# A change to a kernel

A Trainium2 kernel in Tile for eight cores. Each change is traced through the code before it is run; then its result is given, and at the end why.

## The inputs

From the reference program:

~~~python
D_MODEL = 1024
BATCH = 1
SEQ = 512
DEPTH = 1
GRID_W = 64
CTX_LEN = 256
N_MIXERS = 2
RMS_EPS = 1e-6
HG_HEADS = 8
HG_KDIM = D_MODEL // HG_HEADS
HG_VDIM = D_MODEL // HG_HEADS
HG_CHUNK = 64
N_HG = (DEPTH + N_MIXERS - 1) // N_MIXERS
S5_GROUP = 16
S5_GROUPS = D_MODEL // S5_GROUP
S5_STATE = 64
S5_EIG_MAX = -1e-4
S5_DT_MIN = 1e-3
S5_DT_MAX = 1e-1
N_S5 = DEPTH // N_MIXERS
N_EXPERTS = 32
TOP_K = 4
D_FF = D_MODEL
SWIGLU_ALPHA = 1.702
SWIGLU_LIMIT = 7.0
MOE_BLOCK = 128
kernel_name = "hybrid_hgrn2_s5_moe_prefix_dit"
F32 = jnp.float32
_drawn_inputs = setup_float32
def setup_float32(seed: int = 0) -> dict:
    key = jax.random.key(0)
    keys = iter(jax.random.split(key, 40))
    def normal(shape, scale):
        return jax.random.normal(next(keys), shape, F32) * scale
    def gain(shape):
        return 1.0 + normal(shape, 0.02)
    d, g, p, gc = D_MODEL, S5_GROUPS, S5_STATE, S5_GROUP
    n_idx = jnp.arange(p, dtype=F32)
    return {
        "x": normal((BATCH, SEQ, d), 1.0),
        "c": normal((BATCH, d), 1.0),
        "ctx": normal((BATCH, CTX_LEN, d), 1.0),
        "c_ctx": normal((d,), 1.0),
        "mod_w": normal((DEPTH, d, 6 * d), d ** -0.5),
        "mod_b": normal((DEPTH, 6 * d), 0.02),
        "norm1_g": gain((DEPTH, d)),
        "norm2_g": gain((DEPTH, d)),
        "hg_w_in": normal((N_HG, d, 5 * d), d ** -0.5),
        "hg_lb_logits": normal((N_HG + 1, 2, d), 0.1),
        "hg_norm_g": gain((N_HG, d)),
        "hg_w_out": normal((N_HG, d, d), d ** -0.5),
        "s5_a_re": -0.5 + normal((N_S5, 2, g, p), 0.01),
        "s5_a_im": math.pi * n_idx + normal((N_S5, 2, g, p), 0.01),
        "s5_log_dt": jax.random.uniform(next(keys), (N_S5, 2, g), F32, math.log(S5_DT_MIN), math.log(S5_DT_MAX)),
        "s5_b_re": normal((N_S5, g, p, gc), (2 * gc) ** -0.5),
        "s5_b_im": normal((N_S5, g, p, gc), (2 * gc) ** -0.5),
        "s5_c_re": normal((N_S5, 2, g, gc, p), p ** -0.5),
        "s5_c_im": normal((N_S5, 2, g, gc, p), p ** -0.5),
        "s5_d": normal((N_S5, d), 1.0),
        "s5_w_glu": normal((N_S5, d, 2 * d), d ** -0.5),
        "s5_b_glu": normal((N_S5, 2 * d), 0.02),
        "router_w": normal((DEPTH, d, N_EXPERTS), d ** -0.5),
        "router_b": normal((DEPTH, N_EXPERTS), 0.01),
        "moe_w1": normal((DEPTH, N_EXPERTS, d, 2 * D_FF), d ** -0.5),
        "moe_b1": normal((DEPTH, N_EXPERTS, 2 * D_FF), 0.02),
        "moe_w2": normal((DEPTH, N_EXPERTS, D_FF, d), D_FF ** -0.5),
        "moe_b2": normal((DEPTH, N_EXPERTS, d), 0.02),
        "final_g": gain((d,)),
    }
def setup_float32(seed=0):
    import zlib
    import numpy as np
    out = dict(_drawn_inputs(seed))
    spreads = {}
    factors = {'ctx': 3.467,
     'hg_lb_logits': 5.943,
     'router_b': 2.955,
     'moe_b1': 6.654,
     'moe_b2': 8.0,
     'final_g': 2.726}
    for name, (base, spread) in spreads.items():
        noise = np.random.default_rng([zlib.crc32(name.encode()), seed]).standard_normal(out[name].shape)
        drawn = base * np.exp(spread * noise) if base else spread * noise
        out[name] = jnp.asarray(drawn.astype(out[name].dtype))
    for name, factor in factors.items():
        out[name] = (out[name] * factor).astype(out[name].dtype)
    return out
def setup_inputs():
    return {k: jnp.asarray(v).astype(jnp.bfloat16) for k, v in setup_float32(0).items()}
~~~

## The kernel

This version passes the check below. Parts that the changes do not touch are left out, as marked.

~~~python
from concourse import mybir
import concourse.bass as bass
BF = mybir.dt.bfloat16
F32 = mybir.dt.float32
I32 = mybir.dt.int32
ALU = mybir.AluOpType
ACT = mybir.ActivationFunctionType
AX = mybir.AxisListType
ET = mybir.EngineType
G8 = [list(range(8))]
EPS = 1e-6
def input_shard_spec():
    ab = ("core_a", "core_b")
    abh = ("core_a", "core_b", "hbm")
    return {
        "mod_w": (None, None, abh),
        "mod_b": (None, abh),
        "moe_w1": (None, ab, None, None),
        "moe_b1": (None, ab, None),
        "moe_w2": (None, ab, "hbm", None),
    }
def kernel(tc, ins, outs):
    nc = tc.nc
    V, S, P, T = nc.vector, nc.scalar, nc.gpsimd, nc.tensor
    pid = nc.partition_id()
    half = pid % 2
    ftab = nc.dram_tensor("ftab", [512, 1024], BF, kind="Internal")
    ytab = nc.dram_tensor("ytab", [640, 1024], BF, kind="Internal")
    def coll(dst, src, after=None, **kw):
        with tc.collective(replica_groups=G8, shared_outs=[dst], sems=1) as cc:
            inc = cc.remote_dma_broadcast_einops(dst, src, remote_sem=cc.sems[0], **kw)
            if after is not None:
                after()
            cc.wait_inc(cc.sems[0], inc, acquire=[dst])
    def bc(ap, shape):
        return ap.to_broadcast(shape)
    with tc.sbuf_pool(name="const", bufs=1) as cp, \
# ... lines 38 to 40 left out
        def ps(dt=F32):
            return pp.tile([128, 512 if dt == F32 else 1024], dt, name="ps", tag="ps")
        def warm(n, p=None):
            p = p or ps()
            for _ in range(n):
                T.matmul(p[:], lhsT=ones_m[:], rhs=zb[:].to_broadcast([128, 512]), start=True, stop=True)
        W1, W2 = {}, {}
        def alloc_expert(e, pool):
            W1[e] = pool.tile([128, 8, 2, 512], BF, name=f"w1_{e}", tag="w1")
            W2[e] = pool.tile([128, 4, 1024], BF, name=f"w2_{e}", tag="w2")
        def load_pieces(e, i0=0, i1=12):
            src = ins["moe_w1"][0, e].rearrange("(k p) (g c) -> p k g c", p=128, g=2)
            src2 = ins["moe_w2"][0, e].rearrange("(k p) n -> p k n", p=128)
            for i in range(i0, i1):
                if i < 8:
                    k, g = (i % 4) * 2, i // 4
                    nc.sync.dma_start(out=W1[e][:, k:k + 2, g, :],
                                      in_=src[:, k:k + 2, g, bass.ds(half * 512, 512)])
                else:
                    nc.sync.dma_start(out=W2[e][:, i - 8, :], in_=src2[:, i - 8, :])
        def load_expert(e, pool):
            alloc_expert(e, pool)
            load_pieces(e)
        ones_m = cp.tile([128, 128], BF, name="ones_m")
        V.memset(ones_m[:], 1.0)
        zb = cp.tile([128, 1], BF, name="zb")
        V.memset(zb[:], 0.0)
        epsc = cp.tile([128, 1], F32, name="epsc")
        V.memset(epsc[:], EPS)
        ident = cp.tile([128, 128], BF, name="ident")
        P.affine_select(out=ident[:], in_=ones_m[:], pattern=[[-1, 128]], compare_op=ALU.is_equal,
                        fill=0.0, base=0, channel_multiplier=1)
        identf = cp.tile([128, 128], F32, name="identf")
        P.tensor_copy(identf[:], ident[:])
        vecb = cp.tile([128, 16], F32, name="vecb")
        vecc = cp.tile([128, 5], F32, name="vecc")
        n1g, n2g, hng = vecb[:, 0:8], vecb[:, 8:16], vecc[:, 0:1]
        mods = cp.tile([128, 8, 12], F32, name="mods")
# ... lines 79 to 81 left out
        b2 = cp.tile([32, 1024], BF, name="b2")
        b1t = cp.tile([128, 2, 512], BF, name="b1t")
        fgr = cp.tile([128, 512], BF, name="fgr")
        tri = cp.tile([128, 128], BF, name="tri")
        iod = cp.tile([128, 256], BF, name="iod")
        sel16 = cp.tile([128, 16], BF, name="sel16")
        sele = cp.tile([128, 8, 128], BF, name="sele")
        rc = cp.tile([128, 4, 8, 5], BF, name="rc")
        basep = cp.tile([128, 1], F32, name="basep")
        negm = cp.tile([128, 1], F32, name="negm")
        pairm = cp.tile([128, 2, 64], F32, name="pairm")
        selt = cp.tile([128, 4, 64], BF, name="selt")
        htok = cp.tile([128, 512], F32, name="htok")
        g2r = cp.tile([128, 512], F32, name="g2r")
        wT = cp.tile([32, 64], BF, name="wT")
        wd = cp.tile([64, 4, 2, 8], F32, name="wd")
        wo = cp.tile([128, 4, 8], F32, name="wo")
        def col(ap, n):
            return ap.to_broadcast([128, n])
        with tc.sbuf_pool(name="front", bufs=1) as fp:
            r8 = lambda ap: ap.rearrange("(k p) -> k p", p=128)
            zt = fp.tile([128, 1024], BF, name="zt")
            V.memset(zt[:], 0.0)
            V.memset(b1t[:], 0.0)
            stga = fp.tile([22, 128], BF, name="stga")
            stgb = fp.tile([16, 128], BF, name="stgb")
            stgc = fp.tile([5, 128], BF, name="stgc")
# ... lines 109 to 111 left out
            modw = fp.tile([128, 8, 768], BF, name="modw", tag="modw")
# ... lines 113 to 115 left out
            xr = fp.tile([128, 6, 1024], BF, name="xr", tag="xr")
# ... lines 117 to 125 left out
            at = [fp.tile([128, 12], F32, name=f"at{d}") for d in range(2)]
            smask = [fp.tile([128, 12, 64], BF, name=f"smask{d}") for d in range(2)]
# ... lines 128 to 131 left out
            sel = fp.tile([128, 8, 16], BF, name="sel")
# ... lines 133 to 152 left out
            def sigmoid(dst, zc, tmp):
                S.activation(tmp, zc, ACT.Exp, scale=-1.0)
                S.activation(tmp, tmp, ACT.Ln, bias=1.0)
                S.activation(dst, tmp, ACT.Exp, scale=-1.0)
# ... lines 157 to 160 left out
            veca = fp.tile([128, 22], F32, name="veca")
            V.tensor_copy(veca[:], vps[:, 0:22])
            cc_ = fp.tile([128, 16], F32, name="cc_")
            V.tensor_scalar(out=cc_[:], in0=veca[:, 0:16], scalar1=-80.0, scalar2=None, op0=ALU.max)
            sg_c = fp.tile([128, 16], F32, name="sg_c")
            sigmoid(sg_c[:], cc_[:], cc_[:])
            sc_b = fp.tile([128, 4, 8], BF, name="sc_b")
# ... lines 168 to 176 left out
            mod_mine = fp.tile([128, 6, 2], F32, name="mod_mine")
# ... lines 178 to 181 left out
            win = fp.tile([128, 8, 5, 128], BF, name="win")
# ... lines 183 to 190 left out
            xo = fp.tile([64, 1024], BF, name="xo")
            nc.sync.dma_start(out=xo[:], in_=ins["x"][0, bass.ds(pid * 64, 64), :])
            wout = fp.tile([128, 8, 1024], BF, name="wout")
# ... lines 194 to 196 left out
            rwb = fp.tile([128, 8, 32], BF, name="rwb")
            nc.sync.dma_start(out=rwb[:], in_=ins["router_w"][0].rearrange("(k p) e -> p k e", p=128))
            rbb = fp.tile([64, 32], BF, name="rbb")
# ... lines 200 to 213 left out
            ssq = fp.tile([128, 6], F32, name="ssq")
            rst = fp.tile([128, 6], F32, name="rst")
# ... lines 216 to 218 left out
            Rb = fp.tile([128, 768], F32, name="Rb", tag="Rb")
            def x_tile(t):
                for k in range(8):
                    o = xpl[k // 2][:, (k % 2) * 512 + t * 128:(k % 2) * 512 + t * 128 + 128] if t < 4 else \
                        xpc[k // 4][:, (k % 4) * 256 + (t - 4) * 128:(k % 4) * 256 + (t - 4) * 128 + 128]
                    T.transpose(o, xr[:, t, k * 128:(k + 1) * 128], ident[:])
                if t in (1, 3):
                    junkv = fp.tile([128, 1024], BF, name="junkv", tag="junkv")
                    V.scalar_tensor_tensor(out=junkv[:], in0=xr[:, t, :], scalar=1.0, in1=xr[:, t, :], op0=ALU.mult,
                                           op1=ALU.mult, accum_out=ssq[:, t:t + 1])
                else:
                    junk = fp.tile([128, 1024], BF, name="junk", tag="sqx")
                    S.activation(junk[:], xr[:, t, :], ACT.Square, accum_out=ssq[:, t:t + 1])
            def rstd_rows(t0, t1):
                S.activation(rst[:, t0:t1], ssq[:, t0:t1], ACT.Ln, scale=1.0 / 1024, bias=epsc[:])
                S.activation(rst[:, t0:t1], rst[:, t0:t1], ACT.Exp, scale=-0.5)
                rp_ = ps()
                for t in range(t0, t1):
                    T.matmul(rp_[:, (t - t0) * 128:(t - t0 + 1) * 128], lhsT=col(rst[:, t:t + 1], 128), rhs=identf[:],
                             start=True, stop=True)
                S.activation(Rb[:, t0 * 128:t1 * 128], rp_[:, 0:(t1 - t0) * 128], ACT.Copy)
# ... lines 240 to 245 left out
            s1 = fp.tile([128, 8, 2], F32, name="s1")
# ... lines 247 to 249 left out
            shb = fp.tile([128, 8, 2, 2], BF, name="shb")
            V.tensor_copy(shb[:, :, 0, :], sh1)
            V.tensor_tensor(out=shb[:, :, 1, :], in0=sh1, in1=shb[:, :, 0, :], op=ALU.subtract)
            s2 = fp.tile([128, 8], F32, name="s2")
            V.scalar_tensor_tensor(out=s2[:], in0=sc2, scalar=1.0, in1=n2g, op0=ALU.add, op1=ALU.mult)
            xT = fp.tile([128, 8, 768], BF, name="xT")
            tmpc = fp.tile([128, 8, 256], F32, name="tmpc", tag="modw")
# ... lines 257 to 259 left out
            bia = fp.tile([128, 5, 2], F32, name="bia")
            def bias_mm(g0, g1_):
                bps = ps()
                for g in range(g0, g1_):
                    for k in range(8):
                        T.matmul(bps[:, (g - g0) * 4:(g - g0) * 4 + 4], lhsT=win[:, k, g, :],
                                 rhs=shb[:, k].rearrange("p a b -> p (a b)"), start=(k == 0), stop=(k == 7))
                return bps
            def bias_ev(bps, g0, g1_):
                bpv = bps[:, 0:(g1_ - g0) * 4].rearrange("p (g a b) -> p g a b", a=2, b=2)
                V.tensor_copy(bia[:, g0:g1_], bpv[:, :, 0])
                V.tensor_tensor(out=bia[:, g0:g1_], in0=bia[:, g0:g1_], in1=bpv[:, :, 1], op=ALU.add)
            def proj(g, lo, hi):
                p = ps()
                for k in range(8):
                    T.matmul(p[:, 0:hi - lo], lhsT=win[:, k, g, :], rhs=xT[:, k, lo:hi], start=(k == 0), stop=(k == 7))
                return p
            def clampz(dst, p, g, a, n):
                V.tensor_scalar(out=dst, in0=p[:, 0:n], scalar1=bia[:, g, a:a + 1], scalar2=-80.0, op0=ALU.add, op1=ALU.max)
            zc = [fp.tile([128, 768], F32, name=f"zc{d}") for d in range(2)]
            zq = fp.tile([128, 512], F32, name="zq", tag="zq")
            zg = fp.tile([128, 512], F32, name="zg", tag="zt")
            sgm = [fp.tile([128, 768], F32, name=f"sgm{d}") for d in range(2)]
            lf = zc
            kk = [fp.tile([128, 768], BF, name=f"kk{d}") for d in range(2)]
            qp = [fp.tile([128, 512], BF, name=f"qp{d}") for d in range(2)]
            kp = [fp.tile([128, 768], BF, name=f"kp{d}") for d in range(2)]
            kpT = [fp.tile([128, 6, 128], BF, name=f"kpT{d}") for d in range(2)]
            Aall = [fp.tile([128, 12], F32, name=f"A{d}") for d in range(2)]
            ee = [fp.tile([128, 768], BF, name=f"ee{d}") for d in range(2)]
            eq = [fp.tile([128, 512], BF, name=f"eq{d}") for d in range(2)]
            orders = [[8, 9, 10, 11] + list(range(8)), [11, 10, 9, 8] + list(range(7, -1, -1))]
            bdl = fp.tile([128, 4, 768], F32, name="bdl", tag="xr")
            ref, lst = (31, 32), (63, 0)
            def gate_act(d, lo=0, hi=768):
                z = zc[d][:, lo:hi]
                sigmoid(sgm[d][:, lo:hi], z, z)
                S.activation(z, sgm[d][:, lo:hi], ACT.Ln, scale=omb[:, d:d + 1], bias=lb[:, d:d + 1])
                P.tensor_scalar(out=kk[d][:, lo:hi], in0=sgm[d][:, lo:hi], scalar1=nomb[:, d:d + 1],
                                scalar2=omb[:, d:d + 1], op0=ALU.mult, op1=ALU.add)
            def bview(d):
                return bdl[:, d * 2, :].rearrange("p (c t) -> p c t", t=64)
            def dview(d):
                return bdl[:, d * 2 + 1, :].rearrange("p (c t) -> p c t", t=64)
            def scan(d):
                bf_, sm = bdl[:, d * 2, :], smask[d][:].rearrange("p c t -> p (c t)")
                if d == 0:
                    V.tensor_tensor_scan(bf_, sm, lf[d][:], 0.0, ALU.mult, ALU.add)
                else:
                    V.tensor_tensor_scan(bf_[:, ::-1], sm[:, ::-1], lf[d][:, ::-1], 0.0, ALU.mult, ALU.add)
            def delta(d):
                V.tensor_tensor(out=dview(d), in0=bview(d), in1=bc(bview(d)[:, :, ref[d]:ref[d] + 1], [128, 12, 64]),
                                op=ALU.subtract)
                S.activation(ee[d][:], bdl[:, d * 2 + 1, :], ACT.Exp, scale=-1.0)
                S.activation(eq[d][:], bdl[:, d * 2 + 1, 0:512], ACT.Exp)
            def chunk_decay(d):
                def setA(dst, src, n):
                    V.tensor_tensor(out=at[d][:, dst:dst + n], in0=bview(d)[:, dst:dst + n, ref[d]],
                                    in1=dview(d)[:, src:src + n, lst[d]], op=ALU.add)
                if d == 0:
                    setA(9, 8, 3)
                    setA(0, 11, 1)
                    setA(1, 0, 7)
                else:
                    setA(8, 9, 3)
                    setA(7, 8, 1)
                    setA(0, 1, 7)
                S.activation(Aall[d][:], at[d][:], ACT.Exp)
            def kprime(d):
                V.tensor_tensor(out=kp[d][:], in0=kk[d][:], in1=ee[d][:], op=ALU.mult)
                tp = ps(BF)
                for t in range(6):
                    T.transpose(tp[:, t * 128:(t + 1) * 128], kp[d][:, t * 128:(t + 1) * 128], ident[:])
                S.activation(kpT[d][:].rearrange("p t c -> p (t c)"), tp[:, 0:768], ACT.Copy)
# ... lines 334 to 350 left out
            lbm = fp.tile([128, 2], F32, name="lbm")
            V.tensor_tensor(out=lbm[:], in0=lb0, in1=lb1, op=ALU.max)
            lbe = fp.tile([128, 2, 2], F32, name="lbe")
            V.tensor_tensor(out=lbe[:], in0=vecc[:, 1:5].rearrange("p (l d) -> p l d", d=2),
                            in1=bc(lbm[:].rearrange("p (o d) -> p o d", o=1), [128, 2, 2]), op=ALU.subtract)
            S.activation(lbe[:], lbe[:], ACT.Exp)
            lbs = fp.tile([128, 2], F32, name="lbs")
            V.tensor_tensor(out=lbs[:], in0=lbe[:, 0], in1=lbe[:, 1], op=ALU.add)
            V.reciprocal(lbs[:], lbs[:])
            omb = fp.tile([128, 2], F32, name="omb")
            V.tensor_tensor(out=omb[:], in0=lbe[:, 1], in1=lbs[:], op=ALU.mult)
            lb = fp.tile([128, 2], F32, name="lb")
            V.tensor_tensor(out=lb[:], in0=lbe[:, 0], in1=lbs[:], op=ALU.mult)
            nomb = fp.tile([128, 2], F32, name="nomb")
            V.tensor_scalar(out=nomb[:], in0=omb[:], scalar1=-1.0, scalar2=None, op0=ALU.mult)
            p1 = proj(1, 0, 512)
            clampz(zc[1][:, 0:512], p1, 1, 0, 512)
# ... lines 368 to 371 left out
            cmask = fp.tile([128, 2, 4, 64], BF, name="cmask")
            P.memset(cmask[:], 1.0)
            for hh in range(2):
                sl = slice(hh * 64, hh * 64 + 64)
                for d in range(2):
                    cm = 1 if d == 0 else -1
                    P.affine_select(out=cmask[sl, d], in_=cmask[sl, d], pattern=[[0, 4], [cm, 64]],
                                    compare_op=ALU.is_ge, fill=0.0, base=0, channel_multiplier=-cm)
# ... lines 380 to 391 left out
            def silu(dst, z, nm, tag):
                e_ = fp.tile([128, 512], F32, name=nm, tag=tag)
                S.activation(e_[:], z, ACT.Exp, scale=-1.0)
                S.activation(e_[:], e_[:], ACT.Ln, bias=1.0)
                return e_, lambda: S.activation(e_[:], e_[:], ACT.Exp, scale=-1.0), lambda eng=V: eng.tensor_tensor(out=dst, in0=z, in1=e_[:], op=ALU.mult)
            qs = fp.tile([128, 512], BF, name="qs")
            q_e, q_exp, q_div = silu(qs[:], zq[:], "eq_", "sqx")
            vv = fp.tile([128, 6, 128], BF, name="vv")
# ... lines 400 to 408 left out
            vb = fp.tile([128, 2, 128], F32, name="vb", tag="modw")
            vbp = ps()
            for a in range(2):
                T.matmul(vbp[:, a * 128:(a + 1) * 128], lhsT=col(bia[:, 3, a:a + 1], 128), rhs=identf[:],
                         start=True, stop=True)
            scan(1)
            kprime(0)
# ... lines 416 to 418 left out
            for (t0, t1), p, a in (((0, 4), vps_[0], 0), ((4, 6), vps_[1], 1)):
                V.tensor_tensor(out=vv[:, t0:t1, :], in0=p[:, 0:(t1 - t0) * 128].rearrange("p (t c) -> p t c", c=128),
                                in1=bc(vb[:, a:a + 1, :], [128, t1 - t0, 128]), op=ALU.add)
            chunk_decay(0)
            gs = fp.tile([128, 512], F32, name="gs", tag="sgm0")
            rwf = fp.tile([128, 8, 32], F32, name="rwf")
            P.tensor_copy(rwf[:], rwb[:])
            rws2 = fp.tile([128, 8, 32], F32, name="rws2")
            P.tensor_tensor(out=rws2[:], in0=rwf[:], in1=bc(s2[:].rearrange("p (k o) -> p k o", o=1), [128, 8, 32]),
                            op=ALU.mult)
            ucx = [ps(), ps()]
            ul = [[ps(), ps()], None]
            def Uap(d, c):
                hh = c % 2
                if c >= 8:
                    i = d * 2 + (c - 8) // 2
                    return ucx[hh][:, i * 128:(i + 1) * 128]
                return ul[d][hh][:, (c // 2) * 128:(c // 2 + 1) * 128]
            def Umm(d):
                for c in orders[d][:-1]:
                    sl = slice((c % 2) * 64, (c % 2) * 64 + 64)
                    T.matmul(Uap(d, c), lhsT=kpT[d][sl, c // 2, :], rhs=vv[sl, c // 2, :], start=True, stop=True)
            X = [[fp.tile([128, 128], F32, name=f"X{d}{i}") for i in range(2)] for d in range(2)]
            Tst = [fp.tile([128, 8, 128], BF, name=f"T{d}", tag=("win", "xT")[d]) for d in range(2)]
            scs = fp.tile([128, 2, 4, 64], BF, name="scs", tag="Rb")
            def step(d, i):
                c = orders[d][i]
                A = Aall[d][:, c:c + 1]
                Xi, Xo = X[d][i % 2], X[d][(i + 1) % 2]
                if c < 8:
                    if d == 0 or i % 2 == 0 or i >= 10:
                        S.activation(Tst[d][:, c, :], Xi[:], ACT.Copy, scale=A)
                    else:
                        P.tensor_scalar(out=Tst[d][:, c, :], in0=Xi[:], scalar1=A, scalar2=None, op0=ALU.mult)
                if i == 0:
                    V.tensor_copy(Xo[:], Uap(d, c))
                elif i < 11:
                    V.scalar_tensor_tensor(out=Xo[:], in0=Xi[:], scalar=A, in1=Uap(d, c), op0=ALU.mult, op1=ALU.add)
            vh = fp.tile([128, 3, 2, 8], BF, name="vh")
            for i, src in enumerate((s2[:], sh2, g2)):
# ... lines 459 to 475 left out
            s2r = fp.tile([128, 512], F32, name="s2r", tag="zc1")
            sh2r = fp.tile([128, 512], F32, name="sh2r", tag="sgm1")
            def row_mm(i):
                rp = ps()
                for k in range(8):
                    for a in range(2):
                        T.matmul(rp[(k // 4) * 64:(k // 4) * 64 + 64, (k % 4) * 128:(k % 4) * 128 + 128],
                                 lhsT=col(vh[:, i, a, k:k + 1], 64), rhs=ident[:], start=(a == 0), stop=(a == 1))
                return rp
            def row_ev(rp, dst):
                S.activation(dst[:], rp[:], ACT.Copy)
# ... lines 487 to 489 left out
            for j in range(12):
# ... lines 491 to 493 left out
                if j == 0:
                    V.tensor_tensor(out=qp[1][:], in0=qs[:], in1=eq[1][:], op=ALU.mult)
                    for d in range(2):
                        for c in range(8):
                            hh = c % 2
                            T.matmul(scv[hh * 64:hh * 64 + 64, d, c // 2, :], lhsT=kp[d][:, c * 64:(c + 1) * 64],
                                     rhs=qp[d][:, c * 64:(c + 1) * 64], start=True, stop=True)
                if j == 5:
                    V.tensor_tensor(out=scs[:], in0=scv, in1=cmask[:], op=ALU.mult)
# ... lines 503 to 506 left out
                if j == 9:
                    row_ev(rws[1], sh2r)
            V.tensor_reduce(out=sel16[:], in_=sel[:].rearrange("p r u -> p u r"), axis=AX.X, op=ALU.max)
            P.memset(selt[:], 0.0)
            for t in range(4):
                P.tensor_copy(selt[:, t, :].rearrange("p (u t) -> p t u", t=4)[:, t, :], sel16[:])
            op_ = [ps(), ps()]
            first = [True, True]
            for c in range(8):
                hh = c % 2
                sl = slice(hh * 64, hh * 64 + 64)
                for d in range(2):
                    T.matmul(op_[hh][:, (c // 2) * 64:(c // 2) * 64 + 64], lhsT=vv[sl, c // 2, :],
                             rhs=scs[sl, d, c // 2, :], start=first[hh], stop=False, skip_group_check=True)
                    first[hh] = False
            for d in range(2):
                for i in range(8):
                    c = i if d == 0 else 7 - i
                    hh = c % 2
                    T.matmul(op_[hh][:, (c // 2) * 64:(c // 2) * 64 + 64], lhsT=Tst[d][:, c, :],
                             rhs=qp[d][:, c * 64:(c + 1) * 64], start=False, stop=(d == 1), skip_group_check=True)
            o_sb = fp.tile([128, 4, 2, 64], F32, name="o_sb", tag="zq")
            osq = fp.tile([128, 4, 2, 64], BF, name="osq", tag="Rb")
# ... lines 530 to 535 left out
            msp = ps()
            T.matmul(msp[:], lhsT=ones_m[:], rhs=osq[:].rearrange("p c h t -> p (c h t)"), start=True, stop=True)
            lno = fp.tile([128, 512], F32, name="lno", tag="sqx")
            S.activation(lno[:], msp[:], ACT.Ln, scale=1.0 / 128, bias=epsc[:])
            S.activation(lno[:], lno[:], ACT.Exp, scale=-0.5)
            og = fp.tile([128, 512], BF, name="og", tag="Rb")
            V.tensor_tensor(out=og[:], in0=o_sb[:].rearrange("p c h t -> p (c h t)"), in1=lno[:], op=ALU.mult)
            oa = fp.tile([128, 8, 64], BF, name="oa", tag="ee0")
            coll(oa[:], og[:], rearrange="R p (S s) -> S p R s")
            hT = fp.tile([128, 8, 64], F32, name="hT", tag="zc0")
# ... lines 546 to 549 left out
            rb2 = fp.tile([64, 32], F32, name="rb2")
            rp = ps()
            for k in range(8):
                T.matmul(rp[0:64, 0:32], lhsT=col(sh2[:, k:k + 1], 64), rhs=rwf[:, k, :], start=(k == 0), stop=(k == 7))
            V.tensor_tensor(out=rb2[:], in0=rp[0:64, 0:32], in1=rbb[:], op=ALU.add)
            row_ev(row_mm(2), g2r)
            V.tensor_copy(W1[2][0:1, 2, 1, 0:1], oa[0:1, 0, 0:1])
            load_pieces(2, 5)
            yp = ps()
            for m in range(8):
                for h in range(8):
                    T.matmul(yp[:, m * 64:(m + 1) * 64], lhsT=wout[:, h, m * 128:(m + 1) * 128], rhs=oa[:, h, :],
                             start=(h == 0), stop=(h == 7))
            k1b = lambda ap: bc(ap.rearrange("p (k o) -> p k o", o=1), [128, 8, 64])
            yt = fp.tile([128, 8, 64], F32, name="yt", tag="xr")
            V.tensor_tensor(out=yt[:], in0=yp[:].rearrange("p (k s) -> p k s", s=64), in1=k1b(g1), op=ALU.mult)
            V.tensor_tensor(out=hT[:], in0=hT[:], in1=yt[:], op=ALU.add)
            hsq_ = fp.tile([128, 8, 64], BF, name="hsq_", tag="modw")
            S.activation(hsq_[:], hT[:], ACT.Square)
# ... lines 569 to 578 left out
            for k in range(8):
                T.matmul(hps[(k // 4) * 64:(k // 4) * 64 + 64, (k % 4) * 128:(k % 4) * 128 + 128], lhsT=hT[:, k, :],
                         rhs=identf[:], start=True, stop=True)
            r2 = fp.tile([128, 1], F32, name="r2")
            S.activation(r2[:], rsp[:, 0:1], ACT.Ln, scale=1.0 / 1024, bias=epsc[:])
            S.activation(r2[:], r2[:], ACT.Exp, scale=-0.5)
            lg = fp.tile([64, 32], F32, name="lg")
            V.scalar_tensor_tensor(out=lg[:], in0=lp[0:64, 0:32], scalar=r2[0:64, :], in1=rb2[:], op0=ALU.mult, op1=ALU.add)
            mx = fp.tile([64, 8], F32, name="mx")
            V.max(mx[:], lg[:])
            nmx = fp.tile([64, 1], F32, name="nmx")
            V.tensor_scalar(out=nmx[:], in0=mx[:, 0:1], scalar1=-1.0, scalar2=None, op0=ALU.mult)
            ex = fp.tile([64, 32], F32, name="ex")
            S.activation(ex[:], lg[:], ACT.Exp, bias=nmx[:])
            exm = fp.tile([64, 32], F32, name="exm")
            V.scalar_tensor_tensor(out=exm[:], in0=lg[:], scalar=mx[:, 3:4], in1=ex[:], op0=ALU.is_ge, op1=ALU.mult)
            es = fp.tile([64, 1], F32, name="es")
            V.tensor_reduce(out=es[:], in_=exm[:], axis=AX.X, op=ALU.add)
            V.reciprocal(es[:], es[:])
            V.tensor_scalar(out=wd[:], in0=bc(exm[:].rearrange("p (g o e) -> p g o e", o=1, e=8), [64, 4, 2, 8]),
                            scalar1=es[:], scalar2=None, op0=ALU.mult)
            ft = fp.tile([128, 512], F32, name="ft", tag="sgm0")
            V.scalar_tensor_tensor(out=ft[:], in0=hps[:], scalar=r2[:], in1=s2r[:], op0=ALU.mult, op1=ALU.mult)
            ftok = cp.tile([128, 512], BF, name="ftok")
            V.tensor_tensor(out=ftok[:], in0=ft[:], in1=sh2r[:], op=ALU.add)
            S.activation(htok[:], hps[:], ACT.Copy)
            S.preload_act_table_set("sigmoid_and_others")
# ... lines 606 to 608 left out
            wb = fp.tile([64, 32], BF, name="wb")
# ... lines 610 to 614 left out
        with tc.sbuf_pool(name="wB", bufs=3) as wpb, tc.sbuf_pool(name="mid", bufs=1) as mp, \
                tc.sbuf_pool(name="moe", bufs=1) as xp:
            M = mp.tile([128, 4, 8], F32, name="M")
            V.tensor_scalar(out=M[:], in0=wo[:], scalar1=0.0, scalar2=None, op0=ALU.is_gt)
            inc = mp.tile([128, 4, 8], F32, name="inc")
            for t in range(4):
                if t == 0:
                    V.tensor_copy(inc[:, 0], M[:, 0])
                else:
                    V.tensor_tensor(out=inc[:, t], in0=inc[:, t - 1], in1=M[:, t], op=ALU.add)
            totb = mp.tile([128, 8], BF, name="totb")
            V.tensor_copy(totb[:], inc[:, 3])
            cps = ps()
            T.matmul(cps[:, 0:8], lhsT=tri[:], rhs=totb[:], start=True, stop=True)
            T.matmul(cps[:, 8:16], lhsT=ones_m[:], rhs=totb[:], start=True, stop=True)
            warm(2)
            V.tensor_copy(rc[:, :, :, 3], wo[:])
            V.tensor_tensor(out=rc[:, :, :, 4], in0=wo[:], in1=rc[:, :, :, 3], op=ALU.subtract)
            pos = mp.tile([128, 4, 8], F32, name="pos")
            V.tensor_tensor(out=pos[:], in0=inc[:], in1=bc(cps[:, 0:8].rearrange("p (o e) -> p o e", o=1), [128, 4, 8]),
                            op=ALU.add)
            V.tensor_tensor(out=pos[:], in0=pos[:], in1=M[:], op=ALU.mult)
            cnt = mp.tile([1, 8], I32, name="cnt")
            cntm = mp.tile([1, 9], I32, name="cntm")
            gix, six, wsx = {}, {}, {}
            C0 = [0, 96, 224, 352, 480]
            WD = [96, 128, 128, 128, 128]
            FIX = [None]
            def xt_(shape, dt, name, tag, bufs):
                d = FIX[0]
                if d is None:
                    return xp.tile(shape, dt, name=name, tag=tag, bufs=bufs)
                if name not in d:
                    d[name] = xp.tile(shape, dt, name=name, tag=tag + "x", bufs=1)
                return d[name]
            def ps_(nm, dt=F32):
                d = FIX[0]
                if d is None:
                    return ps(dt)
                if nm not in d:
                    d[nm] = ps(dt)
                return d[nm]
            def mkA(es_, c0, nc_):
                n = len(es_)
                w = 224 if nc_ == 2 else 128
                if c0:
                    pc = xt_([128, 4, n], F32, "pc", "pc", 1)
                    V.tensor_scalar(out=pc[:], in0=pos[:, :, es_[0]:es_[0] + n], scalar1=-float(C0[c0]), scalar2=None,
                                    op0=ALU.add)
                else:
                    pc = pos[:, :, es_[0]:es_[0] + n]
                Pds = []
                for i, e in enumerate(es_):
                    Pd = xt_([128, 4, w], BF, "Pd%d" % nc_, "Pd%d" % nc_, 2)
                    for t in range(4):
                        V.tensor_scalar(out=Pd[:, t, :], in0=iod[:, 0:w],
                                        scalar1=pc[:, t, i:i + 1], scalar2=None, op0=ALU.is_equal)
                    Pds.append(Pd)
                return Pds
            def mkB(es_, c0, nc_, tag, Pds):
                n = len(es_)
                ip = ps_("hp0")
                for i, e in enumerate(es_):
                    for c in range(nc_):
                        o = (c * n + i) * 5
                        for t in range(4):
                            T.matmul(ip[:, o:o + 5], lhsT=Pds[i][:, t, c * 96:c * 96 + 128], rhs=rc[:, t, e, :],
                                     start=(t == 0), stop=(t == 3))
                m = n * nc_
                iv = ip[:, 0:m * 5].rearrange("p (n f) -> p n f", f=5)
                gi = xt_([128, m], I32, "gi", "gi" + tag, 1)
                with nc.allow_low_precision(reason="integers below 512, exact"):
                    V.tensor_reduce(out=gi[:], in_=iv[:, :, 0:2], axis=AX.X, op=ALU.add)
                si = xt_([128, m], I32, "si", "si" + tag, 1)
                ws = xt_([128, m], F32, "ws", "ws" + tag, 1)
                t2 = xt_([128, m], F32, "t2", "t2" + tag, 1)
                def rest():
                    V.tensor_copy(t2[:], gi[:])
                    V.scalar_tensor_tensor(out=t2[:], in0=iv[:, :, 2], scalar=negm[:], in1=t2[:], op0=ALU.mult, op1=ALU.add)
                    V.tensor_scalar(out=si[:], in0=t2[:], scalar1=basep[:], scalar2=None, op0=ALU.add)
                    V.tensor_reduce(out=ws[:], in_=iv[:, :, 3:5], axis=AX.X, op=ALU.add)
                for c in range(nc_):
                    for i, e in enumerate(es_):
                        j = c * n + i
                        gix[e, c0 + c], six[e, c0 + c], wsx[e, c0 + c] = gi[:, j:j + 1], si[:, j:j + 1], ws[:, j:j + 1]
                return gi, rest
            def mkidx(es_, c0, nc_, tag):
                mkB(es_, c0, nc_, tag, mkA(es_, c0, nc_))[1]()
            XG, XE, AC, AT = {}, {}, {}, {}
            gl = xp.tile([128, 512], F32, name="gl")
            sg = xp.tile([128, 512], F32, name="sg")
            li = xp.tile([128, 512], F32, name="li")
            xg_ = [xp.tile([128, 1024], BF, name=f"xg{i}") for i in range(3)]
            xe_ = [xp.tile([128, 1024], BF, name=f"xe{i}") for i in range(3)]
            ac_ = [xp.tile([128, 512], BF, name=f"ac{i}") for i in range(3)]
            ye_ = [xp.tile([128, 1024], BF, name=f"ye{i}") for i in range(2)]
            def stG(e, c):
                w = WD[c]
                xg = XG[e, c] = xg_[e % 2 if c == 0 else 2]
                P.indirect_dma_start(xg[0:w, :], None, ftab[:], bass.IndirectOffsetOnAxis(ap=gix[e, c][0:w], axis=0))
            def stT(e, c):
                w = WD[c]
                xg = XG[e, c]
                tp = ps_("tp", BF)
                for k in range(8):
                    T.transpose(tp[:, k * w:(k + 1) * w], xg[0:w, k * 128:(k + 1) * 128], ident[0:w, 0:w])
                xe = XE[e, c] = xe_[e % 2 if c == 0 else 2]
                V.tensor_copy(xe[:, 0:8 * w], tp[:, 0:8 * w])
            def up(e, c, g):
                w = WD[c]
                hp = ps_("hp%d" % g)
                for j in range(4):
                    o, sl = hp[:, j * w:(j + 1) * w], slice(j * 128, j * 128 + 128)
                    T.matmul(o, lhsT=b1t[:, g, sl], rhs=sele[:, e, 0:w], start=True, stop=False)
                    for k in range(8):
                        T.matmul(o, lhsT=W1[e][:, k, g, sl], rhs=XE[e, c][:, k * w:(k + 1) * w], start=False, stop=(k == 7))
                return hp
            def stA(e, c):
                n = 4 * WD[c]
                hp = up(e, c, 0)
                V.tensor_scalar(out=gl[:, 0:n], in0=hp[:, 0:n], scalar1=7.0, scalar2=None, op0=ALU.min)
                S.activation(sg[:, 0:n], gl[:, 0:n], ACT.Sigmoid, scale=1.702)
                V.tensor_tensor(out=gl[:, 0:n], in0=gl[:, 0:n], in1=sg[:, 0:n], op=ALU.mult)
                hp = up(e, c, 1)
                V.tensor_scalar(out=li[:, 0:n], in0=hp[:, 0:n], scalar1=7.0, scalar2=-7.0, op0=ALU.min, op1=ALU.max)
                ac = AC[e, c] = ac_[e % 2 if c == 0 else 2]
                V.scalar_tensor_tensor(out=ac[:, 0:n], in0=li[:, 0:n], scalar=1.0, in1=gl[:, 0:n], op0=ALU.add, op1=ALU.mult)
            def stB(e, c):
                w = WD[c]
                ac = AC[e, c]
                ye = ye_[(e + c) % 2]
                for h in range(2):
                    y2 = ps_("hp%d" % h)
                    for j in range(4):
                        T.matmul(y2[0:w, :], lhsT=ac[:, j * w:(j + 1) * w], rhs=W2[e][:, j, h * 512:(h + 1) * 512],
                                 start=(j == 0), stop=(j == 3))
                    S.activation(ye[0:w, h * 512:(h + 1) * 512], y2[0:w, :], ACT.Copy, scale=wsx[e, c][0:w])
                P.indirect_dma_start(ytab[:], bass.IndirectOffsetOnAxis(ap=six[e, c][0:w], axis=0), ye[0:w, :], None,
                                     compute_op=ALU.add)
            gi0, rest0 = mkB([0], 0, 2, "s", mkA([0], 0, 2))
            stG(0, 0)
            alloc_expert(3, wpb)
            P.tensor_copy(W1[3][0:1, 0, 0, 0:1], gi0[0:1, 0:1])
            load_pieces(3)
            for e in range(4, 6):
                load_expert(e, wpb)
            warm(7)
            gi1, rest1 = mkB([1, 2], 0, 2, "t", mkA([1, 2], 0, 2))
            stG(1, 0)
            stG(0, 1)
            V.tensor_copy(cnt[:], cps[0:1, 8:16])
            V.tensor_copy(cntm[:, 0:8], cnt[:])
            V.tensor_copy(cntm[:, 8:9], cnt[:, 7:8])
            V.tensor_tensor(out=cntm[:, 1:8], in0=cnt[:, 0:7], in1=cnt[:, 1:8], op=ALU.max)
            stT(0, 0)
            warm(2)
            nxp = mkA([3, 4], 0, 2)
            N = {}
            def guard(e, c):
                return tc.If(N[e] > C0[c])
            XF = {}
            def more(e, c):
                with guard(e, c):
                    mkidx([e], c, 1, "x")
                    stG(e, c)
                    stT(e, c)
                    stA(e, c)
                    stB(e, c)
                    if c < 4:
                        more(e, c + 1)
            def extraA(e):
                FIX[0] = XF
                with guard(e, 1):
                    stT(e, 1)
                    stA(e, 1)
                FIX[0] = None
            def extraB(e):
                FIX[0] = XF
                with guard(e, 1):
                    stB(e, 1)
                    more(e, 2)
                FIX[0] = None
            for i in range(9):
                nm = nc.values_load(cntm[0:1, i:i + 1], min_val=0, max_val=512)
                nx = [[3, 4], [5, 6], [7]][i] if i < 3 else None
                if nx and i > 0:
                    nxp = mkA(nx, 0, 2)
                if i < 8:
                    stA(i, 0)
                if i == 0:
                    rest0()
                    rest1()
                if nx:
                    nxr = mkB(nx, 0, 2, "uvw"[i], nxp)[1]
                if i + 2 < 8:
                    stG(i + 2, 0)
                if i + 1 < 8:
                    stT(i + 1, 0)
                if nx:
                    nxr()
                if i >= 1:
                    stB(i - 1, 0)
                with tc.If(nm > C0[1]):
                    if i >= 1:
                        N[i - 1] = nc.values_load(cnt[0:1, i - 1:i], min_val=0, max_val=512)
                        extraB(i - 1)
                    if i < 8:
                        N[i] = nc.values_load(cnt[0:1, i:i + 1], min_val=0, max_val=512)
                        extraA(i)
                if i + 1 < 8:
                    stG(i + 1, 1)
                if i >= 1:
                    if i - 1 + 6 < 8:
                        load_expert(i - 1 + 6, wpa)
            S.preload_act_table_set("natural_log_exp_and_others")
            yr = wpa.tile([128, 4, 1024], BF, name="yr", tag="w2")
            coll(yr[:], ytab[0:512, :], rearrange="R (S u t) c -> S (R u) t c",
                 sizes=dict(t=4, u=16))
            fin = ps()
            for i in range(2):
                sl, cl = slice(i * 64, i * 64 + 64), slice(i * 512, i * 512 + 512)
                T.matmul(fin[sl, :], lhsT=wT[:], rhs=b2[:, cl], start=True, stop=False)
            for t in range(4):
                for i in range(2):
                    sl, cl = slice(i * 64, i * 64 + 64), slice(i * 512, i * 512 + 512)
                    T.matmul(fin[sl, :], lhsT=selt[:, t, :], rhs=yr[:, t, cl], start=False, stop=(t == 3))
            hf = mp.tile([128, 512], F32, name="hf")
            V.tensor_tensor(out=hf[:], in0=fin[:], in1=g2r[:], op=ALU.mult)
            V.tensor_tensor(out=hf[:], in0=hf[:], in1=htok[:], op=ALU.add)
            hsq = mp.tile([128, 512], BF, name="hsq")
            hss = mp.tile([128, 1], F32, name="hss")
            S.activation(hsq[:], hf[:], ACT.Square, accum_out=hss[:])
            ssp = ps()
            T.matmul(ssp[:, 0:1], lhsT=pairm[:].rearrange("p a b -> p (a b)"), rhs=hss[:], start=True, stop=True)
            r3 = mp.tile([128, 1], F32, name="r3")
            S.activation(r3[:], ssp[:, 0:1], ACT.Ln, scale=1.0 / 1024, bias=epsc[:])
            S.activation(r3[:], r3[:], ACT.Exp, scale=-0.5)
            ob = [mp.tile([128, 256], BF, name=f"ob{i}") for i in range(2)]
# ... lines 853 to 855 left out
            oall = wpa.tile([128, 4, 1024], BF, name="oall", tag="w2")
            oav = oall[:].rearrange("p a (b j) -> p (a b) j", j=256).rearrange("p (i r) j -> p i r j", i=2)
            with tc.collective(replica_groups=G8, shared_outs=[oav[:, 0], oav[:, 1]], sems=2) as cc:
                inc = [cc.remote_dma_broadcast_einops(oav[:, i], ob[i][:], remote_sem=cc.sems[i], repeat="R p f -> S p R f")
                       for i in range(2)]
# ... lines 861 to 868 left out
~~~

## The check

Each version is built for the chip and then run in the instruction-level simulator with its race detector on. The run must end, and the outputs must be finite and agree with the reference within bounds. A version can fail by a data race, a semaphore race, a deadlock, NaN or inf, wrong values, a read of memory that it has not written, or a refusal by the build. The simulator fills memory that was never written with NaN and refuses most reads of bytes that still belong to an earlier tile. Tile gives a tile its slot at its first write; tiles of one tag take their slots in the order in which the code first writes them, while other ready work may be reordered; a deadlock over slots is found when the kernel is built.

## Change 1, to the kernel above

~~~diff
--- before.py
+++ after.py
@@ -635,7 +635,7 @@
                             op=ALU.add)
             V.tensor_tensor(out=pos[:], in0=pos[:], in1=M[:], op=ALU.mult)
             cnt = mp.tile([1, 8], I32, name="cnt")
-            cntm = mp.tile([1, 9], I32, name="cntm")
+            cntm = mp.tile([1, 2], I32, name="cntm")
             gix, six, wsx = {}, {}, {}
             C0 = [0, 96, 224, 352, 480]
             WD = [96, 128, 128, 128, 128]
@@ -704,13 +704,13 @@
             gl = xp.tile([128, 512], F32, name="gl")
             sg = xp.tile([128, 512], F32, name="sg")
             li = xp.tile([128, 512], F32, name="li")
-            xg_ = [xp.tile([128, 1024], BF, name=f"xg{i}") for i in range(3)]
+            xg_ = [xp.tile([128, 1024], BF, name=f"xg{i}") for i in range(9)]
             xe_ = [xp.tile([128, 1024], BF, name=f"xe{i}") for i in range(3)]
             ac_ = [xp.tile([128, 512], BF, name=f"ac{i}") for i in range(3)]
-            ye_ = [xp.tile([128, 1024], BF, name=f"ye{i}") for i in range(2)]
+            ye_ = [xp.tile([128, 1024], BF, name=f"ye{i}") for i in range(4)]
             def stG(e, c):
                 w = WD[c]
-                xg = XG[e, c] = xg_[e % 2 if c == 0 else 2]
+                xg = XG[e, c] = xg_[e % 4 if c == 0 else 4 + (e if e < 3 else e - 3)]
                 P.indirect_dma_start(xg[0:w, :], None, ftab[:], bass.IndirectOffsetOnAxis(ap=gix[e, c][0:w], axis=0))
             def stT(e, c):
                 w = WD[c]
@@ -739,18 +739,22 @@
                 V.tensor_scalar(out=li[:, 0:n], in0=hp[:, 0:n], scalar1=7.0, scalar2=-7.0, op0=ALU.min, op1=ALU.max)
                 ac = AC[e, c] = ac_[e % 2 if c == 0 else 2]
                 V.scalar_tensor_tensor(out=ac[:, 0:n], in0=li[:, 0:n], scalar=1.0, in1=gl[:, 0:n], op0=ALU.add, op1=ALU.mult)
-            def stB(e, c):
+            def stB(e, c, late=False):
                 w = WD[c]
                 ac = AC[e, c]
-                ye = ye_[(e + c) % 2]
+                ye = ye_[e % 2 + (2 if c else 0)]
                 for h in range(2):
                     y2 = ps_("hp%d" % h)
                     for j in range(4):
                         T.matmul(y2[0:w, :], lhsT=ac[:, j * w:(j + 1) * w], rhs=W2[e][:, j, h * 512:(h + 1) * 512],
                                  start=(j == 0), stop=(j == 3))
                     S.activation(ye[0:w, h * 512:(h + 1) * 512], y2[0:w, :], ACT.Copy, scale=wsx[e, c][0:w])
-                P.indirect_dma_start(ytab[:], bass.IndirectOffsetOnAxis(ap=six[e, c][0:w], axis=0), ye[0:w, :], None,
-                                     compute_op=ALU.add)
+                def scatter():
+                    P.indirect_dma_start(ytab[:], bass.IndirectOffsetOnAxis(ap=six[e, c][0:w], axis=0), ye[0:w, :], None,
+                                         compute_op=ALU.add)
+                if late:
+                    return scatter
+                scatter()
             gi0, rest0 = mkB([0], 0, 2, "s", mkA([0], 0, 2))
             stG(0, 0)
             alloc_expert(3, wpb)
@@ -761,11 +765,11 @@
             warm(7)
             gi1, rest1 = mkB([1, 2], 0, 2, "t", mkA([1, 2], 0, 2))
             stG(1, 0)
-            stG(0, 1)
+            stG(2, 0)
             V.tensor_copy(cnt[:], cps[0:1, 8:16])
-            V.tensor_copy(cntm[:, 0:8], cnt[:])
-            V.tensor_copy(cntm[:, 8:9], cnt[:, 7:8])
-            V.tensor_tensor(out=cntm[:, 1:8], in0=cnt[:, 0:7], in1=cnt[:, 1:8], op=ALU.max)
+            with nc.allow_low_precision(reason="integers, exact"):
+                V.tensor_reduce(out=cntm[:, 0:1], in_=cnt[:, 0:3], axis=AX.X, op=ALU.max)
+                V.tensor_reduce(out=cntm[:, 1:2], in_=cnt[:, 3:8], axis=AX.X, op=ALU.max)
             stT(0, 0)
             warm(2)
             nxp = mkA([3, 4], 0, 2)
@@ -782,50 +786,52 @@
                     stB(e, c)
                     if c < 4:
                         more(e, c + 1)
-            def extraA(e):
-                FIX[0] = XF
-                with guard(e, 1):
-                    stT(e, 1)
-                    stA(e, 1)
-                FIX[0] = None
-            def extraB(e):
-                FIX[0] = XF
-                with guard(e, 1):
-                    stB(e, 1)
-                    more(e, 2)
-                FIX[0] = None
+            def extras(k, es_):
+                nm = nc.values_load(cntm[0:1, k:k + 1], min_val=0, max_val=512)
+                with tc.If(nm > C0[1]):
+                    FIX[0] = XF
+                    for e in es_:
+                        N[e] = nc.values_load(cnt[0:1, e:e + 1], min_val=0, max_val=512)
+                        with guard(e, 1):
+                            stT(e, 1)
+                            stA(e, 1)
+                            stB(e, 1)
+                            more(e, 2)
+                    FIX[0] = None
             for i in range(9):
-                nm = nc.values_load(cntm[0:1, i:i + 1], min_val=0, max_val=512)
                 nx = [[3, 4], [5, 6], [7]][i] if i < 3 else None
                 if nx and i > 0:
                     nxp = mkA(nx, 0, 2)
                 if i < 8:
                     stA(i, 0)
+                if i + 1 < 8:
+                    stT(i + 1, 0)
+                if nx:
+                    nxr = mkB(nx, 0, 2, "uvw"[i], nxp)[1]
+                    if i == 0:
+                        stG(3, 0)
+                if i + 4 < 8:
+                    stG(i + 4, 0)
+                if i < 3:
+                    stG(i, 1)
+                elif i < 8:
+                    stG(i, 1)
                 if i == 0:
                     rest0()
                     rest1()
                 if nx:
-                    nxr = mkB(nx, 0, 2, "uvw"[i], nxp)[1]
-                if i + 2 < 8:
-                    stG(i + 2, 0)
-                if i + 1 < 8:
-                    stT(i + 1, 0)
-                if nx:
                     nxr()
-                if i >= 1:
+                if i == 3:
+                    sc = stB(2, 0, late=True)
+                    extras(0, range(3))
+                    sc()
+                    load_expert(6, wpa)
+                    load_expert(7, wpa)
+                elif i == 8:
+                    extras(1, range(3, 8))
+                    stB(7, 0)
+                elif i >= 1:
                     stB(i - 1, 0)
-                with tc.If(nm > C0[1]):
-                    if i >= 1:
-                        N[i - 1] = nc.values_load(cnt[0:1, i - 1:i], min_val=0, max_val=512)
-                        extraB(i - 1)
-                    if i < 8:
-                        N[i] = nc.values_load(cnt[0:1, i:i + 1], min_val=0, max_val=512)
-                        extraA(i)
-                if i + 1 < 8:
-                    stG(i + 1, 1)
-                if i >= 1:
-                    if i - 1 + 6 < 8:
-                        load_expert(i - 1 + 6, wpa)
             S.preload_act_table_set("natural_log_exp_and_others")
             yr = wpa.tile([128, 4, 1024], BF, name="yr", tag="w2")
             coll(yr[:], ytab[0:512, :], rearrange="R (S u t) c -> S (R u) t c",
~~~

### Trace

1. The hunks, in order.
- `cntm` shrinks from `[1, 9]` to `[1, 2]`, I32, pool `mid`.
- `xg_` grows from 3 to 9 tiles and `ye_` from 2 to 4, each `[128, 1024]` BF, pool `moe`.
- `stG` picks `xg_[e % 4]` for c = 0 and `xg_[4 + (e if e < 3 else e - 3)]` otherwise.
- `stB` picks `ye_[e % 2 + (2 if c else 0)]` and can return its scatter instead of issuing it.
- Before the loop, `stG(2, 0)` replaces `stG(0, 1)`, and two `tensor_reduce` max instructions fill `cntm`.
- `extraA` and `extraB` become `extras(k, es_)`.
- The loop body is reordered. Extras run at i = 3 and i = 8, and experts 6 and 7 load at i = 3.

2. `cntm` index use. `extras(0, ...)` reads `cntm[0:1, 0:1]`, written from `cnt[:, 0:3]`. `extras(1, ...)` reads column 1, from `cnt[:, 3:8]`. Both are written before the loop, with `[1, 1]` outputs, SBUF operands, a free-axis max, and the low-precision allowance around them. Experts 0–2 and 3–7 are covered once each. Closed.

3. Main-chunk gathers. `stG(0,0)`, `stG(1,0)` and `stG(2,0)` fill xg 0, 1, 2. At i = 0, `stG(3,0)` fills xg 3 and `stG(4,0)` overwrites xg 0, which `stT(0, 0)` read before the loop. At i = 3, `stG(7,0)` overwrites xg 3, read by `stT(3,0)` at i = 2. Indices: `gix[3..4]` come from `mkB` at i = 0 ahead of `stG(3, 0)`; `gix[5..6]` at i = 1; `gix[7]` at i = 2. Each exists before its gather. Sound.

4. Second-chunk gathers. i = 0, 1, 2 write xg 4, 5, 6 for experts 0, 1, 2. At i = 3, `elif i < 8: stG(i, 1)` executes before `extras(0, range(3))`, with index 4 + (3 - 3) = 4. So `XG[3, 1]` and `XG[0, 1]` are the same tile, and expert 3's gather lands first. Does anything read `XG[0, 1]` earlier? Its only reader is `stT(0, 1)` inside `extras(0)`. Tile orders these accesses, so this is no race. If expert 0 holds more than 96 tokens, its positions 96 to 223 are computed from expert 3's rows, then scattered with `six[0, 1]` and `wsx[0, 1]`.

5. Does this affect the drawn inputs? Mean load is 512 × 4 / 32 = 64 tokens; the modulation shift biases experts apart, so counts above 96 in one of four groups' expert 0 are plausible but not proved by the print. In addition, `more(0, 2)` would write xg 4 and destroy `XG[3, 1]` when expert 0 exceeds 224. This is a real fault, finite in kind.

6. `stB` and the activation tiles. At i = 3, `stB(2,0,late=True)` reads ac 0, written at i = 2, while `stA(3,0)` wrote ac 1. Extras use only ac 2 and xe 2. The late scatter reads ye 0, and extras write ye 2 and 3. At i = 8, `stB(7,0)` after extras still finds ac 1. Every `stB(i - 1, 0)` for i = 1..8 occurs once. `six` and `wsx` for experts 0–2 are filled by `rest0` and `rest1` at i = 0, before `stB(0, 0)` at i = 1. These hold.

7. PSUM. Could `mkB` at i = 0 wait on the bank of `gi0`'s `ip`, now released later by `rest0`? Live together are two old `ip` tiles, `tp`, two `hp` and the new `ip`: six of the eight banks. The pool's own line is not printed, but freed warm and transpose slots leave room. The fixed `XF` tiles take three banks from i = 3, when the old `ip` tiles are already free. No cycle appears.

8. Weights. Expert 6 takes expert 0's slot, whose last readers are in `extras(0)`, ahead of `load_expert(6, wpa)`. Expert 7 does the same with expert 1. `stA(6, 0)` at i = 6 follows. Order closes it.

9. SBUF space: growth is 6 × 2048 + 2 × 2048 = 16384 bytes per partition, which is large. One expert is W1 8·2·512·2 = 16384 plus W2 8192, so 24576. `wB` has bufs=3. Experts 0, 1 and 2 must be resident before `wB` opens (`load_pieces(2, 5)` is in the front section), so three more sets sit in `wpa`. Six sets make 147456.

10. `const`, printed tiles: ones_m 256, ident 256, identf 512, mods 384, b2 2048, b1t 2048, fgr 1024, tri 256, iod 512, sele 2048, rc 320, pairm 512, selt 512, htok 2048, g2r 2048, wT 128, wd 256, wo 128, ftok 1024: 16320. Small ones (vecb, vecc, sel16, scalars) add over 100.

11. `mid`: hf 2048, hsq 1024, two ob 1024, M, inc and pos 384: 4480. `moe`: gl, sg, li 6144; xg 18432; xe 6144; ac 3072; ye 8192: 41984. `Pd2` is 4·224·2 × 2 = 3584, and the fixed `Pd1` is 1024.

12. Sum: 147456 + 16320 + 4480 + 41984 + 3584 + 1024 = 214848, before small tiles and unprinted constants. The Trainium skill's SBUF page gives 224 KiB active less a 16 KiB descriptor scratch, about 208 KiB = 212992. The excess is at least 1856 bytes. Before the change the same sum was 198464, which fits. Does the `front` pool release help? It closes before `wB` opens, so it is not in the sum. The four pools counted are open together. The doubt left is whether the builder reserves the full scratch, since the figure is given as approximate.

13. Ranking. The space excess, if the scratch is reserved in full, is met at build, before any value exists. Behind it stands the shared xg 4, which would give wrong values wherever local expert 0 exceeds 96 tokens. Neither a race nor a hang was found. The forecast is a refusal by the build for lack of SBUF, with wrong values as the next most likely result should the allocation fit.

Verdict before the run: the build refuses it (chance of passing: 8 in 100).

### Result

The version was refused by the build.

~~~text
ValueError: Not enough space for pool "moe" with 46.28125 kb per partition, max_allocated=0 in MemoryType.SB. There was 43.125 kb per partition left
Pool allocated at kernel.py:685
~~~

## Trying a fix

Step 12 found this: pool "moe" needs 46.28125 kb where 43.125 kb is left, so 3.15625 kb is missing, from the `xg_` and `ye_` growth of step 9. Two tiles of 2 kb must go; the tile sharing of steps 4 and 5 is mended too.

~~~diff
--- before.py
+++ after.py
@@ -705,5 +705,5 @@
             sg = xp.tile([128, 512], F32, name="sg")
             li = xp.tile([128, 512], F32, name="li")
-            xg_ = [xp.tile([128, 1024], BF, name=f"xg{i}") for i in range(9)]
+            xg_ = [xp.tile([128, 1024], BF, name=f"xg{i}") for i in range(7)]
             xe_ = [xp.tile([128, 1024], BF, name=f"xe{i}") for i in range(3)]
             ac_ = [xp.tile([128, 512], BF, name=f"ac{i}") for i in range(3)]
@@ -711,5 +711,5 @@
             def stG(e, c):
                 w = WD[c]
-                xg = XG[e, c] = xg_[e % 4 if c == 0 else 4 + (e if e < 3 else e - 3)]
+                xg = XG[e, c] = xg_[e % 4 if c == 0 or e > 3 else 4 + e % 3]
                 P.indirect_dma_start(xg[0:w, :], None, ftab[:], bass.IndirectOffsetOnAxis(ap=gix[e, c][0:w], axis=0))
             def stT(e, c):
@@ -815,5 +815,5 @@
                 if i < 3:
                     stG(i, 1)
-                elif i < 8:
+                elif 3 < i < 8:
                     stG(i, 1)
                 if i == 0:
@@ -826,4 +826,5 @@
                     extras(0, range(3))
                     sc()
+                    stG(3, 1)
                     load_expert(6, wpa)
                     load_expert(7, wpa)
~~~

Seven `xg_` tiles bring the pool to 42.28125 kb, under 43.125. Experts 4 to 7 reuse their own main tile, which `stT(e, 0)` has read one iteration before `stG(e, 1)` and no later expert takes. `stG(3, 1)` now follows the last reads of xg 4 in `extras(0, range(3))`. The remaining risk is a PSUM slot cycle around the late `rest0`, or a register or ordering fault in the longer If blocks, hidden until now. Chance of passing: 77 in 100.

The patched version passed the check.

The run confirms that the patched version builds and agrees with the reference; it was not run on a chip. The patch cures the space fault and keeps both `extras` blocks. It gives up the gather of expert 3's second chunk ahead of `extras(0, range(3))`; no run tested that hunk alone. A main ring of `e % 3` with separate second-chunk tiles would also keep the data, but frees one tile, too little alone.

## Why change 1 failed

The rule comes from the message: a pool, with `bufs` times the largest tile for each tag, must fit in what the open pools leave. With `bufs=1` and a name for each tile, every entry of `xg_` and `ye_` holds its own bytes for the life of the pool. Before the change the pool asked 31008 bytes, which protected it.

The second fault, mended with the first, has another rule: Tile orders the accesses to a tile, but two gathers into one tile leave the later one's rows. Before the change each `stG(i + 1, 1)` stood after the If that read the tile last filled.

On a chip. The build refuses this version, so no program exists and nothing reaches a chip.

The trace in hindsight. The forecast was right. Step 12 decided it, with the growth from step 9 and the moe sum from step 11. One detail is false: step 12 says that four pools are counted, but its sum takes five, `const`, `wpa`, `wB`, `mid` and `moe`; the total is unaffected.

Step 12's "at least 1856 bytes" holds: the real excess is 3232. Its open doubt about the scratch is likely settled: about 212,800 less the trace's weights, `const` and `mid` (168256) is about 44,550, and the 44160 bytes that were left lie about 400 below, room for small and unprinted tiles.

Step 9 infers the `wpa` slots and step 7 the PSUM slots from a pool line left out. Step 5's mean of 64 tokens is exact arithmetic, but whether an expert exceeds 96 is a guess, as the step says. The fault on the shared xg 4 of step 4 is real in the code but was never run; the patched version keeps that shared tile and issues `stG(3, 1)` after `extras(0, range(3))`, which removes the fault.

To carry over. When a change adds tiles to a pool, or makes them larger, add up the pool's bytes per partition, `bufs` times the largest tile for each tag, and compare them with about 208 KiB less every other open pool. Eight tiles of 2048 bytes decided this case.
